# Attention over the first query block: key, value and probability buffers without the zero padding block, with matching semaphore counts and PE hook order

A Trainium2 kernel in raw Bass, reviewed for correctness before it was run.

## The reference

~~~python
import jax, jax.numpy as jnp
from jax import lax
import numpy as np
D_MODEL = 1024
BATCH = 1
SEQ = 512
DEPTH = 1
D_CONV = D_MODEL
CONV_WIDTH = 3
HEAD_DIM = 64
N_HEADS = D_MODEL // HEAD_DIM
N_KV_HEADS = N_HEADS // 8
GROUP = N_HEADS // N_KV_HEADS
WINDOW = 128
BLOCK = 128
N_BUCKETS = 32
MAX_DISTANCE = 128
D_FF = 4 * D_MODEL
EPS = 1e-6
NEG_INF = -1e30
Q_COLS = N_HEADS * HEAD_DIM
KV_COLS = N_KV_HEADS * HEAD_DIM
IN_COLS = 3 * D_CONV + Q_COLS + 2 * KV_COLS + 2 * D_MODEL
SPLITS = (D_CONV, 2 * D_CONV, 3 * D_CONV,
          3 * D_CONV + Q_COLS,
          3 * D_CONV + Q_COLS + KV_COLS,
          3 * D_CONV + Q_COLS + 2 * KV_COLS,
          3 * D_CONV + Q_COLS + 2 * KV_COLS + D_MODEL)
kernel_name = "hybrid_conv_swa_gated_block"
def rmsnorm(x, g):
    xf = x.astype(jnp.float32)
    y = xf * lax.rsqrt(jnp.mean(xf * xf, axis=-1, keepdims=True) + EPS)
    return (y * g.astype(jnp.float32)).astype(x.dtype)
def t5_causal_bucket(dist):
    n = np.maximum(dist, 0)
    max_exact = N_BUCKETS // 2
    ratio = np.log(np.maximum(n, max_exact).astype(np.float32) / max_exact) / np.log(MAX_DISTANCE / max_exact)
    large = max_exact + (ratio * (N_BUCKETS - max_exact)).astype(np.int32)
    large = np.minimum(large, N_BUCKETS - 1)
    return np.where(n < max_exact, n, large).astype(np.int32)
def short_conv(u, w):
    c = u.shape[-1]
    return lax.conv_general_dilated(
        u, w[:, None, :].astype(u.dtype), window_strides=(1,),
        padding=[(CONV_WIDTH - 1, 0)],
        dimension_numbers=("NWC", "WIO", "NWC"),
        feature_group_count=c)
def sliding_window_attention(q, k, v, sinks, rel_bias):
    b, t = q.shape[0], q.shape[1]
    nb = t // BLOCK
    qb = q.reshape(b, nb, BLOCK, N_KV_HEADS, GROUP, HEAD_DIM)
    pad = ((0, 0), (BLOCK, 0), (0, 0), (0, 0))
    kp = jnp.pad(k, pad).reshape(b, nb + 1, BLOCK, N_KV_HEADS, HEAD_DIM)
    vp = jnp.pad(v, pad).reshape(b, nb + 1, BLOCK, N_KV_HEADS, HEAD_DIM)
    kb = jnp.concatenate([kp[:, :-1], kp[:, 1:]], axis=2)
    vb = jnp.concatenate([vp[:, :-1], vp[:, 1:]], axis=2)
    s = jnp.einsum("bnqkgd,bnskd->bnkgqs", qb, kb).astype(jnp.float32) * (HEAD_DIM ** -0.5)
    qi = np.arange(BLOCK)[:, None]
    kj = np.arange(2 * BLOCK)[None, :]
    dist = qi + BLOCK - kj
    in_window = (dist >= 0) & (dist < WINDOW)
    bias = rel_bias.astype(jnp.float32)[t5_causal_bucket(dist)]
    bias = jnp.transpose(bias, (2, 0, 1)).reshape(N_KV_HEADS, GROUP, BLOCK, 2 * BLOCK)
    key_pos = np.arange(nb)[:, None] * BLOCK + kj - BLOCK
    mask = in_window[None] & (key_pos >= 0)[:, None, :]
    s = jnp.where(mask[:, None, None], s + bias, NEG_INF)
    sink = jnp.broadcast_to(sinks.astype(jnp.float32).reshape(N_KV_HEADS, GROUP, 1, 1),
                            s.shape[:-1] + (1,))
    p = jax.nn.softmax(jnp.concatenate([s, sink], axis=-1), axis=-1)[..., :-1]
    o = jnp.einsum("bnkgqs,bnskd->bnqkgd", p.astype(vb.dtype), vb)
    return o.reshape(b, t, N_HEADS * HEAD_DIM)
def setup_inputs(seed: int = 0) -> dict:
    key = jax.random.key(seed)
    ks = jax.random.split(key, 14)
    f32 = jnp.float32
    nrm = lambda k, shape, scale: jax.random.normal(k, shape, f32) * scale
    return {
        "x": nrm(ks[0], (BATCH, SEQ, D_MODEL), 1.0),
        "attn_norm_g": 1.0 + nrm(ks[1], (DEPTH, D_MODEL), 0.05),
        "w_in": nrm(ks[2], (DEPTH, D_MODEL, IN_COLS), D_MODEL ** -0.5),
        "conv_w": nrm(ks[3], (DEPTH, CONV_WIDTH, D_CONV), CONV_WIDTH ** -0.5),
        "w_conv_out": nrm(ks[4], (DEPTH, D_CONV, D_MODEL), D_CONV ** -0.5),
        "attn_sinks": nrm(ks[5], (DEPTH, N_HEADS), 0.5),
        "rel_bias": nrm(ks[6], (N_BUCKETS, N_HEADS), 0.5),
        "w_attn_out": nrm(ks[7], (DEPTH, Q_COLS, D_MODEL), Q_COLS ** -0.5),
        "w_o": nrm(ks[8], (DEPTH, D_MODEL, D_MODEL), D_MODEL ** -0.5),
        "mlp_norm_g": 1.0 + nrm(ks[9], (DEPTH, D_MODEL), 0.05),
        "w_up": nrm(ks[10], (DEPTH, D_MODEL, D_FF), D_MODEL ** -0.5),
        "w_down": nrm(ks[11], (DEPTH, D_FF, D_MODEL), D_FF ** -0.5),
        "final_norm_g": 1.0 + nrm(ks[12], (D_MODEL,), 0.05),
    }
def reference(x, attn_norm_g, w_in, conv_w, w_conv_out, attn_sinks, rel_bias, w_attn_out, w_o,
              mlp_norm_g, w_up, w_down, final_norm_g):
    b, t, _ = x.shape
    for l in range(DEPTH):
        h = rmsnorm(x, attn_norm_g[l])
        proj = h @ w_in[l]
        u_b, u_c, u_x, q, k, v, g_conv, g_attn = jnp.split(proj, SPLITS, axis=-1)
        y_conv = (u_b * short_conv(u_c * u_x, conv_w[l])) @ w_conv_out[l]
        attn = sliding_window_attention(
            q.reshape(b, t, N_HEADS, HEAD_DIM),
            k.reshape(b, t, N_KV_HEADS, HEAD_DIM),
            v.reshape(b, t, N_KV_HEADS, HEAD_DIM),
            attn_sinks[l], rel_bias)
        y_attn = attn @ w_attn_out[l]
        mixed = jax.nn.sigmoid(g_conv) * y_conv + jax.nn.sigmoid(g_attn) * y_attn
        x = x + mixed @ w_o[l]
        h2 = rmsnorm(x, mlp_norm_g[l])
        x = x + jnp.square(jax.nn.relu(h2 @ w_up[l])) @ w_down[l]
    return rmsnorm(x, final_norm_g)
_drawn_inputs = setup_inputs
def setup_inputs(seed=0):
    import zlib
    import numpy as np
    out = dict(_drawn_inputs(seed))
    spreads = {}
    factors = {'attn_sinks': 8.0}
    for name, (base, spread) in spreads.items():
        noise = np.random.default_rng([zlib.crc32(name.encode()), seed]).standard_normal(out[name].shape)
        drawn = base * np.exp(spread * noise) if base else spread * noise
        out[name] = __import__('jax').numpy.asarray(drawn.astype(out[name].dtype))
    for name, factor in factors.items():
        out[name] = (out[name] * factor).astype(out[name].dtype)
    return out
~~~

## The kernel before

This version passed the check below.

Parts that the change does not touch are left out, as marked.

~~~python
from contextlib import ExitStack
import numpy as np
import concourse.bass as bass
from concourse import mybir
F32 = mybir.dt.float32
F32R = mybir.dt.float32r
ALU = mybir.AluOpType
ACT = mybir.ActivationFunctionType
P = 128
D = 1024
T = 512
KT = D // P
TB = T // P
HEADS, KV, HD = 16, 2, 64
QUADS = 4
WINDOW, BUCKETS, MAX_DIST = 128, 32, 128
FF = 4 * D
EPS, NEG = 1e-6, -1e30
SCALE = HD ** -0.5
COL_B, COL_C, COL_X, COL_Q = 0, D, 2 * D, 3 * D
COL_KV = 4 * D
COL_GC = COL_KV + 2 * KV * HD
COL_GA = COL_GC + D
SC = 256
S_KV, S_Q = 0, 1
S_MIX = S_Q + 4
S_OUT = S_MIX + 3 * 4
S_WO = S_OUT + 4 * 4
S_MLP = S_WO + 4
STRIPS = S_MLP + 8 * 4
# ... lines 31 to 54 left out
KINDS = (["kv"] + ["q"] * 4 + ["c", "x", "b"] * 4 + ["gc", "co", "ga", "ao"] * 4 + ["up"] * 16)
FREES = {"kv": "DA", "q": "DA", "c": "AA", "x": "DD", "b": "DD", "gc": "AA", "co": "DD", "ga": "AA",
# ... lines 57 to 66 left out
    def __init__(self, reg, first, end):
        self.reg, self.first, self.end = reg, first, end
def at(f, x, step, it):
    if isinstance(it, int):
        return f(x + step * it)
    v = [f(x + step * i) for i in range(it.first, it.end)]
    slope = v[1] - v[0]
    assert all(b - a == slope for a, b in zip(v, v[1:]))
    return it.reg * slope + (v[0] - slope * it.first)
def index(it):
    return it if isinstance(it, int) else it.reg
def first_of(it):
    return it if isinstance(it, int) else it.first
def build(nc, x, attn_norm_g, w_in, conv_w, w_conv_out, attn_sinks, rel_bias, w_attn_out, w_o,
          mlp_norm_g, w_up, w_down, final_norm_g, out):
    ctx = ExitStack()
    with ctx:
        base = -(-nc.sbuf_base // 64) * 64
        top = [base]
# ... lines 86 to 93 left out
        h = place("h", [P, 2, KT, T], F32R)
        qa_at = top[0]
        qa = place("qa", [P, KT, T])
        y = place("y", [P, KT, T])
        mix = place("mix", [P, 2, KT, T], F32R, offset=qa_at)
        hid = place("hid", [P, 2, KT, T], F32R, offset=qa_at)
        one_at = top[0]
        bias = place("bias", [P, HEADS, 2 * P])
        qs = place("qs", [P, KT, 2, P], F32R)
        khi = place("khi", [P, KV, P + T], F32R)
        vnat = place("vnat", [P, TB + 1, KV * HD])
        xn = place("xn", [P, TB, D], offset=one_at)
        ysplit = place("ysplit", [P, 2, KT, T], F32R, offset=one_at)
        top[0] = max(top[0], one_at + 4 * 2 * KT * T)
        two_at = top[0]
        klo = place("klo", [P, KV, P + T], F32R)
        pr = place("pr", [P, 2, 4, 2 * P])
        pt = place("pt", [P, 2, 2, 4 * P], F32R)
        vs = place("vs", [P, 2, KV, 2, HD], F32R)
        pv_low = place("pv_low", [HD, T])
        asplit = place("asplit", [P, 2, KT, T], F32R, offset=two_at)
        res = place("res", [P, TB, D], offset=two_at)
        gfin = place("gfin", [P, D], offset=two_at + 4 * TB * D)
        top[0] = max(top[0], two_at + 4 * 2 * KT * T)
        ta = place("ta", [P, 2, T])
# ... lines 119 to 140 left out
        bias_rows = nc.dram_tensor("bias_rows", (HEADS, 3 * P), F32)
        bank = [ctx.enter_context(nc.psum_tensor(f"bank{i}", [P, T], F32)) for i in range(8)]
        B_SC, B_PT, B_PV, B_VT = 2, 4, 6, 7
        def sem(name):
            return ctx.enter_context(nc.semaphore(name))
# ... lines 146 to 182 left out
        def f32(ap):
            return ap.bitcast(F32)
        def cols(start, size):
            return bass.ds(start, size)
        block = ctx.enter_context(nc.Block())
        @block.sync
        def _(sp):
            def load_chunk(c, step, it, src):
                its = [it] if isinstance(it, int) else range(it.first, it.end)
                backs = [raw_back(c + step * i) for i in its]
# ... lines 193 to 196 left out
                dst = raw[n][:, :].rearrange("p (k n) -> p k n", k=src.shape[1])
                sp.dma_start(dst, src).then_inc(raw_in[n], 16)
            def load_t(s, step, it, w, col):
                v = w.rearrange("(k p) n -> p k n", p=P)
# ... lines 201 to 244 left out
        def _(pool):
# ... lines 246 to 253 left out
            pool.dma_start(sink[:, :], bass.AP(attn_sinks.tensor, 0, [[0, P], [1, HEADS]])).then_inc(table_in, 16)
            g.memset(ext[:, :], NEG).then_inc(ext_step, 1)
            pool.wait_ge(table_in, 16 * 2)
            pool.wait_ge(ext_step, 1)
            bucket = t5_bucket(np.arange(WINDOW))
            for b in range(BUCKETS):
                dist = np.flatnonzero(bucket == b)
                m0, n = 2 * P - 1 - int(dist[-1]), len(dist)
                g.tensor_copy(ext[:, m0:m0 + n], rbt[:, b:b + 1].to_broadcast([HEADS, n])).then_inc(ext_step, 1)
            for t in (f32(khi[:, :, 0:P]), f32(klo[:, :, 0:P]), pr[:, :, :, 0:P], vnat[:, 0, :],
                      tz[:, :, 0:2]):
                g.memset(t, 0.0).then_inc(zeroed, 1)
        N_ZEROED = 5
        @block.tensor
        def _(pe):
            mm = nc.tensor.matmul
            def transposed_strip(s, step, it, t, tstep, rhs, hooks={}, k_wait=None,
                                 bank_wait=None, by_chunk=False):
                first = first_of(it)
                w = wgt[weight_slot(s + step * first)][:, :, :].rearrange("p c (k n) -> p c k n", k=KT)
                quarters = [(j, e) for j in range(2) for e in range(2)]
                if by_chunk:
                    quarters = [(j, e) for e, j in quarters]
                for q, (j, e) in enumerate(quarters):
                    if e == 0 and t + tstep * first > 0:
                        who = FREES[KINDS[t - 1 + tstep * first]][j]
                        wait(pe, (free_act if who == "A" else free_dve)[j],
                             at(lambda v: frees(who, j, v), t - 1, tstep, it))
                    if e == 0 and bank_wait:
                        bank_wait(j)
                    if j == 0:
                        wait(pe, lo_ready, at(lambda v: 2 * v + e + 1, s, step, it))
                    for k in range(4 * e, 4 * e + 4):
                        if j == 0 and k_wait:
                            k_wait(k)
                        wh = w[:, 0, k, j * P:(j + 1) * P]
# ... lines 290 to 293 left out
                    if e == 1:
                        last.then_inc(half_ready[j], 1)
                    for f in hooks.get(q, ()):
                        f()
            def row_strip(s, step, it, m, ch, kh, lhs, k_wait=None, hooks={}):
                w = wgt[weight_slot(s + step * first_of(it))][:, :, :].rearrange("p c (k n) -> p c k n", k=4)
                for b in range(TB):
# ... lines 301 to 303 left out
                    for kk in range(4):
                        k = 4 * kh + kk
                        if b == 0 and kk % 2 == 0:
                            wait(pe, lo_ready, at(lambda v: 2 * v + kk // 2 + 1, s, step, it))
                        if b == 0 and k_wait:
                            k_wait(k)
                        lh = lhs[:, 0, k, b * P:(b + 1) * P]
# ... lines 311 to 314 left out
                        if k == KT - 1:
                            last.then_inc(row_ready, 1)
                        elif kk == 3 and b == TB - 1:
                            last.then_inc(row_part, 1)
                    for f in hooks.get(b, ()):
                        f()
            def scores(n, qd):
                if qd == 0:
                    pe.wait_ge(free_dve[0], 1)
                    pe.wait_ge(zeroed, N_ZEROED)
                    wait(pe, qs_ready, 2 * n + 2)
                wait(pe, logits, 4 * n + qd)
                for i in range(4):
                    head = 4 * qd + i
                    acc = bank[B_SC + i // 2][:, 256 * (i % 2):256 * (i % 2) + 256]
                    q = qs[:, head // 2, head % 2, :]
                    kg = head // (HEADS // KV)
                    mm(acc, q, khi[:, kg, cols(n * P, 2 * P)], start=True, stop=False)
                    last = mm(acc, q, klo[:, kg, cols(n * P, 2 * P)], start=False, stop=True)
                last.then_inc(qk_ready, 1)
            def transpose_probs(n, qd):
                wait(pe, p_ready, 4 * n + (qd + 1))
                wait(pe, pt_ready, 8 * n + 2 * qd)
                for kb in range(2):
                    for i in range(4):
                        c = 2 * (i % 2) + i // 2
                        last = nc.tensor.transpose(bank[B_PT + kb][:, c * P:(c + 1) * P],
                                                   pr[:, qd % 2, i, kb * P:(kb + 1) * P], ident[:, :])
                    last.then_inc(t_ready, 1)
            def values(n, qd):
                wait(pe, pt_ready, 8 * n + (2 * qd + 2))
                if qd == 0:
                    wait(pe, vs_ready, n + 1)
                wait(pe, pv_out, 4 * n + qd)
                kg = qd // 2
                steps = [(kb, part) for kb in range(2) for part in range(2)]
                for e, (kb, part) in enumerate(steps):
                    last = mm(bank[B_PV][:, :], vs[:, kb, kg, :, :].rearrange("p a d -> p (a d)"), pt[:, part, kb, :],
                              start=(e == 0), stop=(e == len(steps) - 1))
                last.then_inc(pv_ready, 1)
            def x_transpose(b, k):
                return nc.tensor.transpose(bank[k][:, b * P:(b + 1) * P], xn[:, b, k * P:(k + 1) * P], ident[:, :])
            pe.wait_ge(ident_step, 3)
            for b in range(TB):
                pe.wait_ge(xn_ready, b + 1)
# ... lines 360 to 373 left out
            def value_transposes():
                pe.wait_ge(free_act[1], 1)
                for b in range(TB):
                    last = nc.tensor.transpose(bank[B_VT][:, b * P:(b + 1) * P], ty[:, 1, b * P:(b + 1) * P],
                                               ident[:, :])
                last.then_inc(vt_done, 1)
            with pe.Fori(0, 2) as i:
                it = Pass(i, 0, 2)
                transposed_strip(S_Q, 2, it, 1, 2, h)
                transposed_strip(S_Q + 1, 2, it, 2, 2, h)
            value_transposes()
            def mixer_block(n, it, before):
                def on(f, m, qd):
                    return lambda: f(m, qd)
                prev = before is not None
                transposed_strip(S_MIX, 3, it, 5, 3, h, hooks={
                    1: ([on(values, before, 2)] if prev else []) + [on(scores, n, 0)],
                    2: [on(transpose_probs, before, 3)] if prev else []})
                transposed_strip(S_MIX + 1, 3, it, 6, 3, h, hooks={
                    0: ([on(values, before, 3)] if prev else []) + [on(scores, n, 1)],
                    2: [on(transpose_probs, n, 0)],
                    3: [on(scores, n, 2)]})
                transposed_strip(S_MIX + 2, 3, it, 7, 3, h, hooks={
                    0: [on(values, n, 0)],
                    1: [on(transpose_probs, n, 1)],
                    2: [on(scores, n, 3)],
                    3: [on(values, n, 1), on(transpose_probs, n, 2)]})
# ... lines 401 to 403 left out
            def branch_group(it, hooks={}):
                transposed_strip(S_OUT, 4, it, 17, 4, h, hooks=hooks)
                transposed_strip(S_OUT + 1, 4, it, 18, 4, ysplit,
                                 k_wait=lambda k: pe.wait_ge(sp_ready, k // 4 + 1) if k % 4 == 0 else None)
                transposed_strip(S_OUT + 2, 4, it, 19, 4, h)
                transposed_strip(S_OUT + 3, 4, it, 20, 4, asplit,
                                 k_wait=lambda k: pe.wait_ge(sp_ready, k // 4 + 3) if k % 4 == 0 else None)
            branch_group(0, {1: [lambda: values(3, 2), lambda: transpose_probs(3, 3)], 3: [lambda: values(3, 3)]})
            with pe.Fori(1, 4) as j:
                branch_group(Pass(j, 1, 4))
            def residual_transposes(b, ch):
# ... lines 415 to 419 left out
                for f in range(4):
                    last = nc.tensor.transpose(bank[4 + f][:, b * P:(b + 1) * P],
                                               res[:, b, 512 * ch + f * P:512 * ch + (f + 1) * P], ident[:, :])
                last.then_inc(rt_ready, 1)
            def rt(b, ch):
                return lambda: residual_transposes(b, ch)
# ... lines 426 to 429 left out
            def mlp_quarter(it, hooks={}):
                for u in range(4):
                    transposed_strip(S_MLP + u, 8, it, 33 + u, 4, h, hooks=hooks if u == 0 else {},
                                     by_chunk=isinstance(it, int) and u == 0,
                                     k_wait=lambda k: pe.wait_ge(h2_ready, k + 1) if u == 0 else None,
                                     bank_wait=lambda j: pe.wait_ge(row_free, index(it) * 8 + (5 + j))
                                     if u == 0 else None)
                for u in range(4):
                    row_strip(S_MLP + 4 + u, 8, it, index(it) + 1, u // 2, u % 2, hid,
                              k_wait=lambda k: pe.wait_ge(hid_ready, index(it) * 8 + (k + 1)) if u < 2 else None)
            mlp_quarter(0, {0: [rt(3, 1)]})
            with pe.Fori(1, 4) as i:
                mlp_quarter(Pass(i, 1, 4))
        @block.scalar
        def _(act):
# ... lines 445 to 456 left out
            def hi_chunks(s, step=0, it=0):
                s1 = s + step * first_of(it)
                for e in range(2):
# ... lines 460 to 463 left out
                    a(wgt[weight_slot(s1)][:, 0, 1024 * e:1024 * e + 1024], raw[raw_slot(c1)][:, :],
                      ACT.Copy).then_inc(hi_ready, 1)
            act.dma_start(prow[0:KT, :], attn_norm_g.rearrange("a (k p) -> (a k) p", p=P)).then_inc(rows_in, 16)
            act.dma_start(prow[KT:2 * KT, :], mlp_norm_g.rearrange("a (k p) -> (a k) p", p=P)).then_inc(rows_in, 16)
# ... lines 468 to 476 left out
            hi_chunks(S_KV)
            act.wait_ge(par_ready, 1)
            act.wait_ge(xt_ready, TB)
            for k in range(KT):
                a(h[:, 0, k, :], bank[k][:, :], ACT.Copy, scale=pcol[:, g1 + k:g1 + k + 1]).then_inc(h_hi, 1)
            hi_chunks(S_Q)
            act.wait_ge(half_ready[0], 1)
            for kg in range(KV):
                for up in range(2):
                    a(khi[HD * up:HD * up + HD, kg, P:P + T], bank[0][HD * kg:HD * kg + HD, :], ACT.Copy,
                      scale=SCALE).then_inc(k_hi, 1)
            act.wait_ge(half_ready[1], 1)
            a(ty[:, 1, :], bank[1][:, :], ACT.Copy).then_inc(free_act[1], 1)
            with act.Fori(0, 2) as i:
                for e in range(2):
                    hi_chunks(S_Q + 1 + e, 2, Pass(i, 0, 2))
                    act.wait_ge(half_ready[1], i * 2 + (2 + e))
                    a(qa[:, cols(i * 4 + (2 * e + 1), 1), :], bank[1][:, :].rearrange("p (a n) -> p a n", a=1),
                      ACT.Copy).then_inc(free_act[1], 1)
            def stage_queries(n):
                wait(act, qk_ready, 4 * n)
                act.wait_ge(free_dve[0], frees("D", 0, S_MIX - 1))
                act.wait_ge(free_act[1], frees("A", 1, S_MIX - 1))
                for par in range(2):
                    half = slice(HD * par, HD * par + HD)
                    a(qs[half, :, par, ::-1], qa[half, :, cols(n * P, P)], ACT.Copy).then_inc(qs_hi, 1)
            def stage_values(n):
                if isinstance(n, int):
                    act.wait_ge(v_ready, 1)
                    act.wait_ge(zeroed, N_ZEROED)
                wait(act, pv_ready, 4 * n)
                a(vs[:, :, :, 0, :], vnat[:, cols(n, 2), :].rearrange("p b (g d) -> p b g d", g=KV),
                  ACT.Copy).then_inc(vs_hi, 1)
            def exponentials(n, qd, first):
                wait(act, shift_ready, 4 * n + (qd + 1))
                lo = P if first else 0
                for i in range(4):
                    v = pr[:, qd % 2, i, lo:2 * P]
                    a(v, v, ACT.Exp, bias=neg_m[:, qd % 2, i:i + 1], accum_out=den[:, qd % 2, i:i + 1])
                a(snk_d[:, qd % 2, :], snk_d[:, qd % 2, :], ACT.Exp).then_inc(exp_ready, 1)
            def probs_hi(n, qd):
                wait(act, pv_ready, 4 * n + qd)
                for kb in range(2):
                    wait(act, t_ready, 8 * n + (2 * qd + kb + 1))
                    a(pt[:, 0, kb, :], bank[B_PT + kb][:, :], ACT.Copy).then_inc(pt_hi, 1)
            def lo_share(n, qd):
                wait(act, pv_ready, 4 * n + (qd + 1))
                a(pv_low[:, :], bank[B_PV][HD:2 * HD, :], ACT.Copy).then_inc(low_out, 1)
            def mixer_block(n, it, before):
                if before is not None:
                    probs_hi(before, 2)
                stage_queries(n)
                hi_chunks(S_MIX + 1, 3, it)
                if before is not None:
                    lo_share(before, 2)
                for j in range(2):
                    act.wait_ge(half_ready[j], at(lambda v: v + 1, 5, 3, it))
                    a(ta[:, j, :], bank[j][:, :], ACT.Copy).then_inc(free_act[j], 1)
                    if j == 0 and before is not None:
                        probs_hi(before, 3)
                hi_chunks(S_MIX + 2, 3, it)
                if before is not None:
                    lo_share(before, 3)
                exponentials(n, 0, before is None)
                stage_values(n)
                exponentials(n, 1, before is None)
                probs_hi(n, 0)
                hi_chunks(S_MIX + 3, 3, it)
                exponentials(n, 2, before is None)
                lo_share(n, 0)
                probs_hi(n, 1)
                lo_share(n, 1)
                exponentials(n, 3, before is None)
            mixer_block(0, 0, None)
            with act.Fori(1, TB) as n:
                mixer_block(n, Pass(n, 1, TB), n - 1)
            def split(dst, src, e):
                a(dst[:, 0, 4 * e:4 * e + 4, :], src[:, 4 * e:4 * e + 4, :], ACT.Copy).then_inc(sp_hi, 1)
            def gate(j, t, it):
                used = at(lambda v: frees("D", j, v - 1), t, 4, it)
                act.wait_ge(half_ready[j], at(lambda v: v + 1, t, 4, it))
                act.wait_ge(free_dve[j], used)
                a(ta[:, j, :], bank[j][:, :], ACT.Sigmoid).then_inc(free_act[j], 1)
            def branch_group(it, first):
# ... lines 561 to 585 left out
                for j in range(2):
                    act.wait_ge(mix_f, index(it) * 2 + (j + 1))
                    a(mix[:, 0, cols(index(it) * 2 + j, 1), :], ty[:, j:j + 1, :], ACT.Copy).then_inc(mix_hi, 1)
            branch_group(0, True)
            with act.Fori(1, 4) as j:
                branch_group(Pass(j, 1, 4), False)
            a(rms3[:, 1, 0:1], eps[:, :], ACT.Sqrt)
            def norm_hi(ch):
                act.wait_ge(rt_ready, TB * (ch + 1))
                for f in range(4):
                    k = 4 * ch + f
                    a(h[:, 0, k, :], bank[4 + f][:, :], ACT.Copy, scale=pcol[:, g2 + k:g2 + k + 1]).then_inc(h2_hi, 1)
            hi_chunks(S_WO + 1)
            act.wait_ge(half_ready[1], transposed_before(S_WO))
# ... lines 600 to 605 left out
            norm_hi(1)
            def mlp_quarter(it, first=False, last=False):
                for u in range(4):
                    hi_chunks(S_MLP + u + 1, 8, it)
                    for j in range(2):
                        act.wait_ge(half_ready[j], at(lambda v: v + 1, 33 + u, 4, it))
                        a(ta[:, j, :], bank[j][:, :], ACT.Relu).then_inc(free_act[j], 1)
                        act.wait_ge(sqr, index(it) * 8 + (2 * u + j + 1))
                        a(hid[:, 0, 2 * u + j, :], ty[:, j, :], ACT.Copy).then_inc(hid_hi, 1)
                    if first and u == 0:
                        for b in range(TB):
                            act.wait_ge(ss2_ready, b) if b else None
                            a(scratch, res[:, b, :], ACT.Square, accum_out=ss2[:, b:b + 1]).then_inc(ss2_ready, 1)
                for u in range(4):
# ... lines 620 to 629 left out
                    if last and u == 3:
                        act.wait_ge(root3_part, 1)
                        for b in range(TB):
# ... lines 633 to 639 left out
                            act.wait_ge(fin_step, b + 1)
                            a(res[:, b, 0:512], res[:, b, 0:512], ACT.Copy, scale=rms3[:, 2, b:b + 1]).then_inc(out_left, 1)
            mlp_quarter(0, first=True)
            with act.Fori(1, 3) as i:
# ... lines 644 to 646 left out
        def _(dve):
            v = nc.vector
            def lo_chunks(s, step=0, it=0):
                s1 = s + step * first_of(it)
                for e in range(2):
                    wait(dve, hi_ready, at(lambda w: 2 * w + e + 1, s, step, it))
                    w = wgt[weight_slot(s1)]
                    v.tensor_tensor(w[:, 1, 1024 * e:1024 * e + 1024], raw[raw_slot(2 * s1 + e)][:, :],
                                    f32(w[:, 0, 1024 * e:1024 * e + 1024]), ALU.subtract).then_inc(lo_ready, 1)
            for b in range(TB):
                dve.wait_ge(root_done, b + 1)
                v.reciprocal(rms[:, 1, b:b + 1], rms[:, 0, b:b + 1]).then_inc(rms_step, 1)
                dve.wait_ge(rms_step, b + 1)
                v.tensor_scalar(xn[:, b, :], xn[:, b, :], rms[:, 1, b:b + 1], None, ALU.mult).then_inc(xn_ready, 1)
                if b == 1:
                    dve.wait_ge(par_t, 1)
                    v.tensor_copy(pcol[:, :], bank[KT - 1][:, 0:5 * KT]).then_inc(par_ready, 1)
            lo_chunks(S_KV)
            for k in range(KT):
                dve.wait_ge(h_hi, k + 1)
                v.scalar_tensor_tensor(out=h[:, 1, k, :], in0=bank[k][:, :], scalar=pcol[:, g1 + k:g1 + k + 1],
                                       in1=f32(h[:, 0, k, :]), op0=ALU.mult, op1=ALU.subtract).then_inc(h_ready, 1)
            lo_chunks(S_Q)
            for kg in range(KV):
                src = slice(HD * kg, HD * kg + HD)
                dve.wait_ge(k_hi, 2 * kg + 2)
                for up in range(2):
                    i = v.scalar_tensor_tensor(out=klo[HD * up:HD * up + HD, kg, P:P + T], in0=bank[0][src, :],
                                               scalar=SCALE, in1=f32(khi[src, kg, P:P + T]), op0=ALU.mult,
                                               op1=ALU.subtract)
            i.then_inc(free_dve[0], 1)
            with dve.Fori(0, 2) as i:
                for e in range(2):
                    lo_chunks(S_Q + 1 + e, 2, Pass(i, 0, 2))
                    dve.wait_ge(half_ready[0], i * 2 + (2 + e))
                    v.tensor_copy(qa[:, cols(i * 4 + 2 * e, 1), :], bank[0][:, :].rearrange("p (a n) -> p a n", a=1)
                                  ).then_inc(free_dve[0], 1)
            dve.wait_ge(vt_done, 1)
            v.tensor_copy(vnat[:, 1:TB + 1, :], bank[B_VT][:, :].rearrange("p (b n) -> p b n", b=TB)).then_inc(v_ready, 1)
            def stage_queries(n):
                for par in range(2):
                    half, other = slice(HD * par, HD * par + HD), slice(HD - HD * par, 2 * HD - HD * par)
                    wait(dve, qs_hi, 2 * n + (par + 1))
                    v.tensor_tensor(qs[other, :, par, ::-1], qa[half, :, cols(n * P, P)], f32(qs[half, :, par, ::-1]),
                                    ALU.subtract).then_inc(qs_ready, 1)
            def stage_values(n):
                wait(dve, vs_hi, n + 1)
                for kb in range(2):
                    i = v.tensor_tensor(vs[:, kb, :, 1, :],
                                        vnat[:, cols(n + kb, 1), :].rearrange("p b (g d) -> p (b g) d", g=KV),
                                        f32(vs[:, kb, :, 0, :]), ALU.subtract)
                i.then_inc(vs_ready, 1)
            def add_bias(n, qd, first):
                wait_apart(dve, qk_ready, 4 * n + (qd + 1))
                lo = P if first else 0
                for i in range(4):
                    head = 4 * qd + i
                    i_ = v.tensor_tensor_reduce(
                        out=pr[:, qd % 2, i, lo:2 * P], in0=bank[B_SC + i // 2][:, 256 * (i % 2) + lo:256 * (i % 2) + 256],
                        in1=bias[:, head, lo:2 * P], scale=1.0, scalar=sink[:, head:head + 1], op0=ALU.add,
                        op1=ALU.max, accum_out=top_m[:, qd % 2, i:i + 1])
                i_.then_inc(logits, 1)
                wait(dve, logits, 4 * n + (qd + 1))
                v.tensor_scalar(neg_m[:, qd % 2, :], top_m[:, qd % 2, :], -1.0, None, ALU.mult)
                v.tensor_tensor(snk_d[:, qd % 2, :], sink[:, 4 * qd:4 * qd + 4], top_m[:, qd % 2, :],
                                ALU.subtract).then_inc(shift_ready, 1)
            def normalise(n, qd, first):
                s = qd % 2
                wait(dve, exp_ready, 4 * n + (qd + 1))
                v.tensor_tensor(tot[:, s, :], den[:, s, :], snk_d[:, s, :], ALU.add).then_inc(tot_ready, 1)
                wait(dve, tot_ready, 4 * n + (qd + 1))
                v.reciprocal(rec[:, s, :], tot[:, s, :]).then_inc(rec_ready, 1)
                wait(dve, rec_ready, 4 * n + (qd + 1))
                lo = P if first else 0
                for i in range(4):
                    w = pr[:, s, i, lo:2 * P]
                    i_ = v.tensor_scalar(w, w, rec[:, s, i:i + 1], None, ALU.mult)
                i_.then_inc(p_ready, 1)
            def probs_lo(n, qd):
                for kb in range(2):
                    wait(dve, pt_hi, 8 * n + (2 * qd + kb + 1))
                    v.tensor_tensor(pt[:, 1, kb, :], bank[B_PT + kb][:, :], f32(pt[:, 0, kb, :]),
                                    ALU.subtract).then_inc(pt_ready, 1)
            def attention_out(n, qd):
                wait_apart(dve, low_out, 4 * n + (qd + 1))
                for par in range(2):
                    hi, lo = (t[0:HD, 256 * par:256 * par + 256].rearrange("p (a n) -> p a n", a=2)[:, :, ::-1]
                              for t in (bank[B_PV], pv_low))
                    i = v.tensor_tensor(qa[HD * par:HD * par + HD, 2 * qd:2 * qd + 2, cols(n * P, P)], hi, lo, ALU.add)
                i.then_inc(pv_out, 1)
            def conv(n, it, j):
                dve.wait_ge(half_ready[j], at(lambda w: w + 1, 6, 3, it))
                dve.wait_ge(free_act[j], at(lambda w: frees("A", j, w), 5, 3, it))
                v.tensor_tensor(tz[:, j, 2:T + 2], bank[j][:, :], ta[:, j, :], ALU.mult).then_inc(free_dve[j], 1)
                dve.wait_ge(free_dve[j], at(lambda w: frees("D", j, w), 6, 3, it))
                def tap(i):
                    return pcol[:, cols(n * 2 + (j + (2 + i) * KT), 1)]
                v.tensor_scalar(ty[:, j, :], tz[:, j, 2:T + 2], tap(2), None, ALU.mult).then_inc(conv1, 1)
                for i in (1, 0):
                    dve.wait_ge(conv1, n * 6 + (3 * j + 2 - i))
                    v.scalar_tensor_tensor(out=ty[:, j, :], in0=tz[:, j, i:T + i], scalar=tap(i), in1=ty[:, j, :],
                                           op0=ALU.mult, op1=ALU.add).then_inc(conv1, 1)
            def conv_gate(n, it, j):
                dve.wait_ge(half_ready[j], at(lambda w: w + 1, 7, 3, it))
                wait(dve, conv1, n * 6 + (3 * j + 3))
                v.tensor_tensor(y[:, cols(n * 2 + j, 1), :], bank[j][:, :].rearrange("p (a n) -> p a n", a=1),
                                ty[:, j:j + 1, :], ALU.mult).then_inc(free_dve[j], 1)
            def mixer_block(n, it, before):
                first = before is None
                if not first:
                    probs_lo(before, 2)
                stage_queries(n)
                lo_chunks(S_MIX + 1, 3, it)
                if not first:
                    attention_out(before, 2)
                add_bias(n, 0, first)
                if not first:
                    probs_lo(before, 3)
                lo_chunks(S_MIX + 2, 3, it)
                if not first:
                    attention_out(before, 3)
                add_bias(n, 1, first)
                normalise(n, 0, first)
                stage_values(n)
                conv(n, it, 0)
                probs_lo(n, 0)
                conv(n, it, 1)
                add_bias(n, 2, first)
                normalise(n, 1, first)
                lo_chunks(S_MIX + 3, 3, it)
                attention_out(n, 0)
                conv_gate(n, it, 0)
                probs_lo(n, 1)
                normalise(n, 2, first)
                add_bias(n, 3, first)
                conv_gate(n, it, 1)
                attention_out(n, 1)
                normalise(n, 3, first)
            dve.wait_ge(bias_in, 16)
            dve.wait_ge(zeroed, N_ZEROED)
            mixer_block(0, 0, None)
            with dve.Fori(1, TB) as n:
                mixer_block(n, Pass(n, 1, TB), n - 1)
            def split(dst, src, e, done):
                dve.wait_ge(sp_hi, done + 1)
                v.tensor_tensor(dst[:, 1, 4 * e:4 * e + 4, :], src[:, 4 * e:4 * e + 4, :],
                                f32(dst[:, 0, 4 * e:4 * e + 4, :]), ALU.subtract).then_inc(sp_ready, 1)
            def branch_group(it, first):
                i = index(it)
# ... lines 796 to 808 left out
                for j in range(2):
                    dve.wait_ge(half_ready[j], at(lambda w: w + 1, 18, 4, it))
                    dve.wait_ge(free_act[j], at(lambda w: frees("A", j, w), 17, 4, it))
                    v.tensor_tensor(tz[:, j, 0:T], bank[j][:, :], ta[:, j, :], ALU.mult).then_inc(free_dve[j], 1)
                lo_chunks(S_OUT + 3, 4, it)
                lo_chunks(S_OUT + 4, 4, it)
                for j in range(2):
                    dve.wait_ge(half_ready[j], at(lambda w: w + 1, 20, 4, it))
                    dve.wait_ge(free_act[j], at(lambda w: frees("A", j, w), 19, 4, it))
                    v.tensor_tensor(ty[:, j, :], bank[j][:, :], ta[:, j, :], ALU.mult).then_inc(free_dve[j], 1)
                    dve.wait_ge(free_dve[j], at(lambda w: frees("D", j, w), 20, 4, it))
                    v.tensor_tensor(ty[:, j, :], ty[:, j, :], tz[:, j, 0:T], ALU.add).then_inc(mix_f, 1)
                    dve.wait_ge(mix_f, i * 2 + (j + 1))
                    dve.wait_ge(mix_hi, i * 2 + (j + 1))
                    v.tensor_tensor(mix[:, 1, cols(i * 2 + j, 1), :], ty[:, j:j + 1, :],
                                    f32(mix[:, 0, cols(i * 2 + j, 1), :]), ALU.subtract).then_inc(mix_ready, 1)
            branch_group(0, True)
            with dve.Fori(1, 4) as j:
                branch_group(Pass(j, 1, 4), False)
            def norm_lo(ch):
                for f in range(4):
                    k = 4 * ch + f
                    dve.wait_ge(h2_hi, k + 1)
                    v.scalar_tensor_tensor(out=h[:, 1, k, :], in0=bank[4 + f][:, :], scalar=pcol[:, g2 + k:g2 + k + 1],
                                           in1=f32(h[:, 0, k, :]), op0=ALU.mult, op1=ALU.subtract).then_inc(h2_ready, 1)
            def add_mixers(ch):
                for b in range(TB):
                    dve.wait_ge(row_ready, 4 * ch + b + 1)
                    r = res[:, b, 512 * ch:512 * ch + 512]
                    v.tensor_tensor(r, bank[4 + b if ch == 0 else b][:, :], r, ALU.add).then_inc(row_free, 1)
            lo_chunks(S_WO + 1)
            dve.wait_ge(res_in, 32)
# ... lines 841 to 847 left out
            def add_mlp(i, ch, b):
                wait(dve, row_ready, i * 8 + (8 + 4 * ch + b + 1))
                r = res[:, b, 512 * ch:512 * ch + 512]
                v.scalar_tensor_tensor(out=r, in0=bank[4 + b if ch == 0 else b][:, :], scalar=rr2[:, 1, b:b + 1],
                                       in1=r, op0=ALU.mult, op1=ALU.add).then_inc(row_free, 1)
            def final_norm(b):
                dve.wait_ge(root3_done, b + 1)
# ... lines 855 to 857 left out
                v.scalar_tensor_tensor(out=r, in0=r, scalar=rms3[:, 2, b:b + 1], in1=gfin[:, 512:D],
                                       op0=ALU.mult, op1=ALU.mult).then_inc(out_right, 1)
            def mlp_quarter(it, first=False, last=False):
                i = index(it)
                for u in range(4):
# ... lines 863 to 893 left out
INPUTS = ["x", "attn_norm_g", "w_in", "conv_w", "w_conv_out", "attn_sinks", "rel_bias", "w_attn_out", "w_o",
          "mlp_norm_g", "w_up", "w_down", "final_norm_g"]
def kernel(**inputs):
# ... lines 897 to 900 left out
    for name in INPUTS:
        v = np.ascontiguousarray(inputs[name])
        arrays[f"in_{name}"] = v
        t = nc.dram_tensor(f"in_{name}", v.shape, mybir.dt.from_np(v.dtype), kind="ExternalInput").ap()
        drop = name in ("x", "w_in", "w_conv_out", "w_attn_out", "w_o", "w_up", "w_down")
        args.append(t.rearrange("a b c -> (a b) c") if drop else t)
    result = nc.dram_tensor("out_0", (1, T, D), F32, kind="ExternalOutput").ap()
# ... lines 908 to 911 left out
~~~

## The change

The first query block has no earlier keys, so the change removes the zero block in front of `khi`, `klo` and `vnat` and the memsets that filled it and the left half of `pr`. A helper, `keys_of`, tells each stage which key blocks exist, so block 0 computes scores, transposes, splits and values for one key block only. Where one step stands in for two, the semaphore rises by 2, so later waits keep their numbers. The first scores of a block also move one quarter later on the PE, ahead of the transposes of the previous block.

~~~diff
--- before.py
+++ after.py
@@ -72,8 +72,10 @@
     v = [f(x + step * i) for i in range(it.first, it.end)]
     slope = v[1] - v[0]
     assert all(b - a == slope for a, b in zip(v, v[1:]))
     return it.reg * slope + (v[0] - slope * it.first)
+def keys_of(n):
+    return ((1,), P) if isinstance(n, int) and n == 0 else ((0, 1), 0)
 def index(it):
     return it if isinstance(it, int) else it.reg
 def first_of(it):
     return it if isinstance(it, int) else it.first
@@ -99,15 +101,15 @@
         hid = place("hid", [P, 2, KT, T], F32R, offset=qa_at)
         one_at = top[0]
         bias = place("bias", [P, HEADS, 2 * P])
         qs = place("qs", [P, KT, 2, P], F32R)
-        khi = place("khi", [P, KV, P + T], F32R)
-        vnat = place("vnat", [P, TB + 1, KV * HD])
+        khi = place("khi", [P, KV, T], F32R)
+        vnat = place("vnat", [P, TB, KV * HD])
         xn = place("xn", [P, TB, D], offset=one_at)
         ysplit = place("ysplit", [P, 2, KT, T], F32R, offset=one_at)
         top[0] = max(top[0], one_at + 4 * 2 * KT * T)
         two_at = top[0]
-        klo = place("klo", [P, KV, P + T], F32R)
+        klo = place("klo", [P, KV, T], F32R)
         pr = place("pr", [P, 2, 4, 2 * P])
         pt = place("pt", [P, 2, 2, 4 * P], F32R)
         vs = place("vs", [P, 2, KV, 2, HD], F32R)
         pv_low = place("pv_low", [HD, T])
@@ -259,12 +261,9 @@
             for b in range(BUCKETS):
                 dist = np.flatnonzero(bucket == b)
                 m0, n = 2 * P - 1 - int(dist[-1]), len(dist)
                 g.tensor_copy(ext[:, m0:m0 + n], rbt[:, b:b + 1].to_broadcast([HEADS, n])).then_inc(ext_step, 1)
-            for t in (f32(khi[:, :, 0:P]), f32(klo[:, :, 0:P]), pr[:, :, :, 0:P], vnat[:, 0, :],
-                      tz[:, :, 0:2]):
-                g.memset(t, 0.0).then_inc(zeroed, 1)
-        N_ZEROED = 5
+            g.memset(tz[:, :, 0:2], 0.0).then_inc(zeroed, 1)
         @block.tensor
         def _(pe):
             mm = nc.tensor.matmul
             def transposed_strip(s, step, it, t, tstep, rhs, hooks={}, k_wait=None,
@@ -320,35 +319,37 @@
                         f()
             def scores(n, qd):
                 if qd == 0:
                     pe.wait_ge(free_dve[0], 1)
-                    pe.wait_ge(zeroed, N_ZEROED)
                     wait(pe, qs_ready, 2 * n + 2)
                 wait(pe, logits, 4 * n + qd)
+                kbs, lo = keys_of(n)
+                keys = cols((n + kbs[0] - 1) * P, len(kbs) * P)
                 for i in range(4):
                     head = 4 * qd + i
-                    acc = bank[B_SC + i // 2][:, 256 * (i % 2):256 * (i % 2) + 256]
+                    acc = bank[B_SC + i // 2][:, 256 * (i % 2) + lo:256 * (i % 2) + 256]
                     q = qs[:, head // 2, head % 2, :]
                     kg = head // (HEADS // KV)
-                    mm(acc, q, khi[:, kg, cols(n * P, 2 * P)], start=True, stop=False)
-                    last = mm(acc, q, klo[:, kg, cols(n * P, 2 * P)], start=False, stop=True)
+                    mm(acc, q, khi[:, kg, keys], start=True, stop=False)
+                    last = mm(acc, q, klo[:, kg, keys], start=False, stop=True)
                 last.then_inc(qk_ready, 1)
             def transpose_probs(n, qd):
                 wait(pe, p_ready, 4 * n + (qd + 1))
                 wait(pe, pt_ready, 8 * n + 2 * qd)
-                for kb in range(2):
+                kbs, _ = keys_of(n)
+                for kb in kbs:
                     for i in range(4):
                         c = 2 * (i % 2) + i // 2
                         last = nc.tensor.transpose(bank[B_PT + kb][:, c * P:(c + 1) * P],
                                                    pr[:, qd % 2, i, kb * P:(kb + 1) * P], ident[:, :])
-                    last.then_inc(t_ready, 1)
+                    last.then_inc(t_ready, 2 // len(kbs))
             def values(n, qd):
                 wait(pe, pt_ready, 8 * n + (2 * qd + 2))
                 if qd == 0:
                     wait(pe, vs_ready, n + 1)
                 wait(pe, pv_out, 4 * n + qd)
                 kg = qd // 2
-                steps = [(kb, part) for kb in range(2) for part in range(2)]
+                steps = [(kb, part) for kb in keys_of(n)[0] for part in range(2)]
                 for e, (kb, part) in enumerate(steps):
                     last = mm(bank[B_PV][:, :], vs[:, kb, kg, :, :].rearrange("p a d -> p (a d)"), pt[:, part, kb, :],
                               start=(e == 0), stop=(e == len(steps) - 1))
                 last.then_inc(pv_ready, 1)
@@ -386,10 +387,10 @@
                 def on(f, m, qd):
                     return lambda: f(m, qd)
                 prev = before is not None
                 transposed_strip(S_MIX, 3, it, 5, 3, h, hooks={
-                    1: ([on(values, before, 2)] if prev else []) + [on(scores, n, 0)],
-                    2: [on(transpose_probs, before, 3)] if prev else []})
+                    1: [on(values, before, 2)] if prev else [],
+                    2: [on(scores, n, 0)] + ([on(transpose_probs, before, 3)] if prev else [])})
                 transposed_strip(S_MIX + 1, 3, it, 6, 3, h, hooks={
                     0: ([on(values, before, 3)] if prev else []) + [on(scores, n, 1)],
                     2: [on(transpose_probs, n, 0)],
                     3: [on(scores, n, 2)]})
@@ -482,9 +483,9 @@
             hi_chunks(S_Q)
             act.wait_ge(half_ready[0], 1)
             for kg in range(KV):
                 for up in range(2):
-                    a(khi[HD * up:HD * up + HD, kg, P:P + T], bank[0][HD * kg:HD * kg + HD, :], ACT.Copy,
+                    a(khi[HD * up:HD * up + HD, kg, :], bank[0][HD * kg:HD * kg + HD, :], ACT.Copy,
                       scale=SCALE).then_inc(k_hi, 1)
             act.wait_ge(half_ready[1], 1)
             a(ty[:, 1, :], bank[1][:, :], ACT.Copy).then_inc(free_act[1], 1)
             with act.Fori(0, 2) as i:
@@ -502,24 +503,26 @@
                     a(qs[half, :, par, ::-1], qa[half, :, cols(n * P, P)], ACT.Copy).then_inc(qs_hi, 1)
             def stage_values(n):
                 if isinstance(n, int):
                     act.wait_ge(v_ready, 1)
-                    act.wait_ge(zeroed, N_ZEROED)
                 wait(act, pv_ready, 4 * n)
-                a(vs[:, :, :, 0, :], vnat[:, cols(n, 2), :].rearrange("p b (g d) -> p b g d", g=KV),
+                kbs, _ = keys_of(n)
+                blocks = cols(n + kbs[0] - 1, len(kbs))
+                a(vs[:, kbs[0]:2, :, 0, :], vnat[:, blocks, :].rearrange("p b (g d) -> p b g d", g=KV),
                   ACT.Copy).then_inc(vs_hi, 1)
-            def exponentials(n, qd, first):
+            def exponentials(n, qd):
                 wait(act, shift_ready, 4 * n + (qd + 1))
-                lo = P if first else 0
+                _, lo = keys_of(n)
                 for i in range(4):
                     v = pr[:, qd % 2, i, lo:2 * P]
                     a(v, v, ACT.Exp, bias=neg_m[:, qd % 2, i:i + 1], accum_out=den[:, qd % 2, i:i + 1])
                 a(snk_d[:, qd % 2, :], snk_d[:, qd % 2, :], ACT.Exp).then_inc(exp_ready, 1)
             def probs_hi(n, qd):
                 wait(act, pv_ready, 4 * n + qd)
-                for kb in range(2):
+                kbs, _ = keys_of(n)
+                for kb in kbs:
                     wait(act, t_ready, 8 * n + (2 * qd + kb + 1))
-                    a(pt[:, 0, kb, :], bank[B_PT + kb][:, :], ACT.Copy).then_inc(pt_hi, 1)
+                    a(pt[:, 0, kb, :], bank[B_PT + kb][:, :], ACT.Copy).then_inc(pt_hi, 2 // len(kbs))
             def lo_share(n, qd):
                 wait(act, pv_ready, 4 * n + (qd + 1))
                 a(pv_low[:, :], bank[B_PV][HD:2 * HD, :], ACT.Copy).then_inc(low_out, 1)
             def mixer_block(n, it, before):
@@ -536,18 +539,18 @@
                         probs_hi(before, 3)
                 hi_chunks(S_MIX + 2, 3, it)
                 if before is not None:
                     lo_share(before, 3)
-                exponentials(n, 0, before is None)
+                exponentials(n, 0)
                 stage_values(n)
-                exponentials(n, 1, before is None)
+                exponentials(n, 1)
                 probs_hi(n, 0)
                 hi_chunks(S_MIX + 3, 3, it)
-                exponentials(n, 2, before is None)
+                exponentials(n, 2)
                 lo_share(n, 0)
                 probs_hi(n, 1)
                 lo_share(n, 1)
-                exponentials(n, 3, before is None)
+                exponentials(n, 3)
             mixer_block(0, 0, None)
             with act.Fori(1, TB) as n:
                 mixer_block(n, Pass(n, 1, TB), n - 1)
             def split(dst, src, e):
@@ -670,10 +673,10 @@
             for kg in range(KV):
                 src = slice(HD * kg, HD * kg + HD)
                 dve.wait_ge(k_hi, 2 * kg + 2)
                 for up in range(2):
-                    i = v.scalar_tensor_tensor(out=klo[HD * up:HD * up + HD, kg, P:P + T], in0=bank[0][src, :],
-                                               scalar=SCALE, in1=f32(khi[src, kg, P:P + T]), op0=ALU.mult,
+                    i = v.scalar_tensor_tensor(out=klo[HD * up:HD * up + HD, kg, :], in0=bank[0][src, :],
+                                               scalar=SCALE, in1=f32(khi[src, kg, :]), op0=ALU.mult,
                                                op1=ALU.subtract)
             i.then_inc(free_dve[0], 1)
             with dve.Fori(0, 2) as i:
                 for e in range(2):
@@ -681,25 +684,25 @@
                     dve.wait_ge(half_ready[0], i * 2 + (2 + e))
                     v.tensor_copy(qa[:, cols(i * 4 + 2 * e, 1), :], bank[0][:, :].rearrange("p (a n) -> p a n", a=1)
                                   ).then_inc(free_dve[0], 1)
             dve.wait_ge(vt_done, 1)
-            v.tensor_copy(vnat[:, 1:TB + 1, :], bank[B_VT][:, :].rearrange("p (b n) -> p b n", b=TB)).then_inc(v_ready, 1)
+            v.tensor_copy(vnat[:, :, :], bank[B_VT][:, :].rearrange("p (b n) -> p b n", b=TB)).then_inc(v_ready, 1)
             def stage_queries(n):
                 for par in range(2):
                     half, other = slice(HD * par, HD * par + HD), slice(HD - HD * par, 2 * HD - HD * par)
                     wait(dve, qs_hi, 2 * n + (par + 1))
                     v.tensor_tensor(qs[other, :, par, ::-1], qa[half, :, cols(n * P, P)], f32(qs[half, :, par, ::-1]),
                                     ALU.subtract).then_inc(qs_ready, 1)
             def stage_values(n):
                 wait(dve, vs_hi, n + 1)
-                for kb in range(2):
+                for kb in keys_of(n)[0]:
                     i = v.tensor_tensor(vs[:, kb, :, 1, :],
-                                        vnat[:, cols(n + kb, 1), :].rearrange("p b (g d) -> p (b g) d", g=KV),
+                                        vnat[:, cols(n + kb - 1, 1), :].rearrange("p b (g d) -> p (b g) d", g=KV),
                                         f32(vs[:, kb, :, 0, :]), ALU.subtract)
                 i.then_inc(vs_ready, 1)
-            def add_bias(n, qd, first):
+            def add_bias(n, qd):
                 wait_apart(dve, qk_ready, 4 * n + (qd + 1))
-                lo = P if first else 0
+                _, lo = keys_of(n)
                 for i in range(4):
                     head = 4 * qd + i
                     i_ = v.tensor_tensor_reduce(
                         out=pr[:, qd % 2, i, lo:2 * P], in0=bank[B_SC + i // 2][:, 256 * (i % 2) + lo:256 * (i % 2) + 256],
@@ -709,25 +712,26 @@
                 wait(dve, logits, 4 * n + (qd + 1))
                 v.tensor_scalar(neg_m[:, qd % 2, :], top_m[:, qd % 2, :], -1.0, None, ALU.mult)
                 v.tensor_tensor(snk_d[:, qd % 2, :], sink[:, 4 * qd:4 * qd + 4], top_m[:, qd % 2, :],
                                 ALU.subtract).then_inc(shift_ready, 1)
-            def normalise(n, qd, first):
+            def normalise(n, qd):
                 s = qd % 2
                 wait(dve, exp_ready, 4 * n + (qd + 1))
                 v.tensor_tensor(tot[:, s, :], den[:, s, :], snk_d[:, s, :], ALU.add).then_inc(tot_ready, 1)
                 wait(dve, tot_ready, 4 * n + (qd + 1))
                 v.reciprocal(rec[:, s, :], tot[:, s, :]).then_inc(rec_ready, 1)
                 wait(dve, rec_ready, 4 * n + (qd + 1))
-                lo = P if first else 0
+                _, lo = keys_of(n)
                 for i in range(4):
                     w = pr[:, s, i, lo:2 * P]
                     i_ = v.tensor_scalar(w, w, rec[:, s, i:i + 1], None, ALU.mult)
                 i_.then_inc(p_ready, 1)
             def probs_lo(n, qd):
-                for kb in range(2):
+                kbs, _ = keys_of(n)
+                for kb in kbs:
                     wait(dve, pt_hi, 8 * n + (2 * qd + kb + 1))
                     v.tensor_tensor(pt[:, 1, kb, :], bank[B_PT + kb][:, :], f32(pt[:, 0, kb, :]),
-                                    ALU.subtract).then_inc(pt_ready, 1)
+                                    ALU.subtract).then_inc(pt_ready, 2 // len(kbs))
             def attention_out(n, qd):
                 wait_apart(dve, low_out, 4 * n + (qd + 1))
                 for par in range(2):
                     hi, lo = (t[0:HD, 256 * par:256 * par + 256].rearrange("p (a n) -> p a n", a=2)[:, :, ::-1]
@@ -758,33 +762,33 @@
                 stage_queries(n)
                 lo_chunks(S_MIX + 1, 3, it)
                 if not first:
                     attention_out(before, 2)
-                add_bias(n, 0, first)
+                add_bias(n, 0)
                 if not first:
                     probs_lo(before, 3)
                 lo_chunks(S_MIX + 2, 3, it)
                 if not first:
                     attention_out(before, 3)
-                add_bias(n, 1, first)
-                normalise(n, 0, first)
+                add_bias(n, 1)
+                normalise(n, 0)
                 stage_values(n)
                 conv(n, it, 0)
                 probs_lo(n, 0)
                 conv(n, it, 1)
-                add_bias(n, 2, first)
-                normalise(n, 1, first)
+                add_bias(n, 2)
+                normalise(n, 1)
                 lo_chunks(S_MIX + 3, 3, it)
                 attention_out(n, 0)
                 conv_gate(n, it, 0)
                 probs_lo(n, 1)
-                normalise(n, 2, first)
-                add_bias(n, 3, first)
+                normalise(n, 2)
+                add_bias(n, 3)
                 conv_gate(n, it, 1)
                 attention_out(n, 1)
-                normalise(n, 3, first)
+                normalise(n, 3)
             dve.wait_ge(bias_in, 16)
-            dve.wait_ge(zeroed, N_ZEROED)
+            dve.wait_ge(zeroed, 1)
             mixer_block(0, 0, None)
             with dve.Fori(1, TB) as n:
                 mixer_block(n, Pass(n, 1, TB), n - 1)
             def split(dst, src, e, done):
~~~

## The check

The check is the build for the chip, then a run in the instruction-level simulator with its race detector on. The run must end, and the outputs must be finite and agree with the reference within bounds. The ways it can end:

A. it passes
B. a data race: two accesses to the same memory (SBUF, PSUM or DRAM) that nothing orders, a PSUM bank conflict among them
C. a semaphore race: a wait that different increments can meet, or an increment or clear that is not ordered with a wait and can change what the wait sees
D. deadlock or hang: instructions wait on each other for ever, whether the build finds the cycle, the simulator stops, or the run times out
E. NaN or inf turns up in an output or on the way
F. wrong values: finite, but they differ from the reference by more than the check allows
G. a read of memory that was never written or still holds another tile's data, or an access out of bounds
H. the build refuses the kernel: no space, an operand or instruction that the hardware rules do not allow, or a check of the builder such as low-precision accumulation
I. the chip stops the program with an error

## The review, before the run

**Least trusted place: `keys_of(n)` when `n` is the previous block inside a loop.** It returns `((1,), P)` only for `isinstance(n, int) and n == 0`. Block 0 is not finished in the peeled `mixer_block(0, 0, None)`. Its quads 2 and 3 are finished in the first trip of `mixer_block(n, Pass(n, 1, TB), n - 1)`. There `before` is a register expression whose runtime value is 0, so `keys_of(before)` gives `((0, 1), 0)`. Python emits one loop body, so trip n=1 treats block 0 as having two key blocks.

Trip n=1, with before = 0:
- **`probs_hi(before, 2)`**: the peeled `transpose_probs(0, 2)` wrote only bank 5 and raised `t_ready` to 6. The kb=0 wait is for 5, so it passes. ACT copies bank 4 into `pt[:, 0, 0, :]`. Bank 4 still holds transposed `xn` from the start, which is finite but not probabilities. `probs_lo` adds its low part, and `pt_ready` becomes 6.
- **`values(before, 2)`**: waits are `pt_ready` 6, `pv_out` 2 and a `vs_ready` value already met. Its steps include kb=0, so it multiplies by `vs[:, 0, 1, :, :]`. `stage_values(0)` wrote only `vs[:, 1:2, :, 0, :]` on ACT and kb=1 on DVE. `stage_values(1)` fills kb=0 only after `pv_ready` 4, which is after this read. No shown line writes `vs[:, 0]` earlier.
- **`transpose_probs(before, 3)`**: for kb=0 it reads `pr[:, 1, i, 0:128]`. `add_bias(0, 1)` and `add_bias(0, 3)` wrote only from column `lo = P`. The memset of `pr[:, :, :, 0:P]` that used to cover these columns is deleted.

The old code survived this body because `pr`'s left half and `vnat`'s block 0 were zero. Padding made the generic two-block path correct for block 0, and removing it requires peeling these tail stages as well.

Aliasing does not rescue it in the visible layout. `xn` takes 16384 bytes at `one_at`, all inside `bias`. `pr` and `vs` lie past `two_at = one_at + 32768`. `asplit` and `res` cover that area only later. The simulator therefore has NaN in both places. The NaN enters bank 6 at `values(0, 2)`, then `pv_low`, `qa` for heads 8–15 of tokens 0–127, and `asplit`. The attention projection carries it into the output. Even with stale finite data there, the result would be wrong.

**Checked and found safe**
- Counts: `t_ready`, `pt_hi` and `pt_ready` gain 2 per quad on either path, so the 8-per-block waits hold. The mix of +2 (quads 0 and 1, and for `t_ready` also quad 2) and +1+1 (the rest) never leaves a wait short.
- Indices for current `n`: block 0 keys start at 0 with length 128. Loop keys start at `(n-1)*P` with length 256 and end by 512. `vnat` blocks are n-1 and n.
- Int tail: `values(3, 2)`, `transpose_probs(3, 3)` and `values(3, 3)` get both blocks correctly, since 3 != 0.
- `values(0, 0)` and `values(0, 1)`: two matmuls with correct `start` and `stop`.
- `zeroed` is now 1, and DVE waits for it before `conv` reads `tz[:, :, 0:2]`. PE and ACT no longer read anything that a memset counted by `zeroed` fills.
- Moved `scores(n, 0)`: DVE needs it for `add_bias(n, 0)`, before `probs_lo(before, 3)`. PE issues it in the same hook, ahead of `transpose_probs(before, 3)`, whose waits are already met. `values(before, 3)` comes in the next strip. No cycle found.
- `vs` reuse: stage writes wait for `pv_ready` 4n. `pr` reuse keeps the old ordering through `pt_hi`, and bank 4/5 reuse through `pt_ready`, so no new race is seen.
- Compute increments of 2 are unusual; a builder that allowed only 1 would refuse them. This is a small remaining doubt.

The fault is a read of unwritten SBUF. It should show as NaN, because nothing but the NaN fill marks those bytes.

Chances: A 4, B 2, C 2, D 2, E 64, F 6, G 16, H 3, I 1.

Forecast: E.

## The result

The version read memory that it had not written, or went out of bounds.

~~~text
RuntimeError: Attempt to read data for sbuf tensor vs_70 (id: 27) accessed memory that's uninitialized
~~~

## The repair

A later version passed the same check. Against the failing version:

~~~diff
--- before.py
+++ after.py
@@ -256,19 +256,21 @@
             pool.dma_start(sink[:, :], bass.AP(attn_sinks.tensor, 0, [[0, P], [1, HEADS]])).then_inc(table_in, 16)
             g.memset(ext[:, :], NEG).then_inc(ext_step, 1)
             pool.wait_ge(table_in, 16 * 2)
             pool.wait_ge(ext_step, 1)
             bucket = t5_bucket(np.arange(WINDOW))
             for b in range(BUCKETS):
                 dist = np.flatnonzero(bucket == b)
                 m0, n = 2 * P - 1 - int(dist[-1]), len(dist)
                 g.tensor_copy(ext[:, m0:m0 + n], rbt[:, b:b + 1].to_broadcast([HEADS, n])).then_inc(ext_step, 1)
-            g.memset(tz[:, :, 0:2], 0.0).then_inc(zeroed, 1)
+            for t in (pr[:, :, :, 0:P], f32(vs[:, 0, :, :, :]), tz[:, :, 0:2]):
+                g.memset(t, 0.0).then_inc(zeroed, 1)
+        N_ZEROED = 3
         @block.tensor
         def _(pe):
             mm = nc.tensor.matmul
             def transposed_strip(s, step, it, t, tstep, rhs, hooks={}, k_wait=None,
                                  bank_wait=None, by_chunk=False):
                 first = first_of(it)
                 w = wgt[weight_slot(s + step * first)][:, :, :].rearrange("p c (k n) -> p c k n", k=KT)
                 quarters = [(j, e) for j in range(2) for e in range(2)]
                 if by_chunk:
@@ -781,19 +783,19 @@
                 attention_out(n, 0)
                 conv_gate(n, it, 0)
                 probs_lo(n, 1)
                 normalise(n, 2)
                 add_bias(n, 3)
                 conv_gate(n, it, 1)
                 attention_out(n, 1)
                 normalise(n, 3)
             dve.wait_ge(bias_in, 16)
-            dve.wait_ge(zeroed, 1)
+            dve.wait_ge(zeroed, N_ZEROED)
             mixer_block(0, 0, None)
             with dve.Fori(1, TB) as n:
                 mixer_block(n, Pass(n, 1, TB), n - 1)
             def split(dst, src, e, done):
                 dve.wait_ge(sp_hi, done + 1)
                 v.tensor_tensor(dst[:, 1, 4 * e:4 * e + 4, :], src[:, 4 * e:4 * e + 4, :],
                                 f32(dst[:, 0, 4 * e:4 * e + 4, :]), ALU.subtract).then_inc(sp_ready, 1)
             def branch_group(it, first):
                 i = index(it)
~~~

## Which parts matter

Each of these was run through the same check:

- only the part of the repair at lines 265 to 265 (from `g.memset(tz[:, :, 0:2], 0.0).then_inc(zeroed, 1)`) of the failing version: failed with a data race ("RaceCondition: Single-core race (core 0) / READ(tz_76) without proper synchronization with prior op WRITE(tz_76) which is Pool instruction #46, but this READ is only synchronized with Pool instructions through #44. / Prior Instruction I-500 :  PL Memset out=[dt.float32@tz_76_set:[[1028, 128], [514, 2], [1, 2]]] mode=Const constant=0  update:S[zeroed]++1")

## Why

**The fault.** The change gives block 0 one key block through `keys_of`, which tests `isinstance(n, int) and n == 0`. Block 0 is not finished in the peeled `mixer_block(0, 0, None)`. Its last stages are emitted once inside the `Fori(1, TB)` loop with `before` equal to `n - 1`. There `before` is a register expression, so `keys_of(before)` returns `((0, 1), 0)`. In the first trip (n = 1, before = 0) block 0 is therefore treated as having two key blocks.

**Order of events up to the PE's read:**

1. The peeled block ends with `transpose_probs(0, 2)` on the one-block path, and `t_ready` reaches 6. `pt_hi` and `pt_ready` stand at 4.
2. In trip n = 1, `probs_hi(before, 2)` and `probs_lo(before, 2)` handle both key blocks and raise `pt_ready` to 6. For kb = 0 they read bank 4. In the code shown, bank 4 was last written by the transposes of `xn`, so it is written memory.
3. The quarter-1 hook of strip `S_MIX` runs `values(before, 2)`. Its waits are `pt_ready` 6 and `pv_out` 2, and both are met. Its first step is kb = 0, which reads `vs[:, 0, 1, :, :]`.

No shown line has written that part of `vs`. `stage_values(0)` wrote only `vs[:, kbs[0]:2, :, 0, :]` on ACT and kb = 1 on DVE, with `kbs` equal to `(1,)`. `stage_values(1)` waits for `pv_ready` 4, which `values(0, 3)` raises later. So the tool reports uninitialized memory in `vs_70`.

A second read of the same kind follows in quarter 2. `transpose_probs(before, 3)` reads `pr[:, 1, i, 0:P]`, while `add_bias` and `normalise` on block 0 wrote only from column P. The run stopped before reaching it.

The earlier version ran these two-block tail stages safely. It memset the left half of `pr` and block 0 of `vnat`, from which `vs` for kb = 0 became zero.

**The repair.** It does not peel the tail. It memsets `pr[:, :, :, 0:P]` and `f32(vs[:, 0, :, :, :])`.

The `vs` memset makes the reported read find written zeros. It also makes the result right, because zero times the stale but finite `pt` for quad 2 adds nothing. The `pr` memset covers the later transpose. This is a cure and does not merely silence the check.

By the code, only `pr[:, 1, :, 0:P]` and `vs[:, 0, 1]` need a memset, since the loop reads block 0 for quads 2 and 3 only. That narrower memset was not run.

**The wait.** The change to `dve.wait_ge(zeroed, N_ZEROED)` belongs with the memsets. The part run with the new memsets alone left the wait at 1. The first memset, of `pr`, meets that wait, while the `tz` memset now comes third. DVE's read of `tz` in `conv` was then a race: the tool names Pool #46 as the write and #44 as the last instruction ordered. With 3, the DVE semaphores that PE and ACT wait on also order their accesses to `pr` and `vs` behind the memsets.

The repair leaves alone the moved `scores(n, 0)`, the increments of `2 // len(kbs)` and the shifted indices of `khi`, `klo` and `vnat`. They passed with it and are not the cause.

**Not settled.** The tool message names neither an instruction nor a trip; the place comes from counting the code. The part run stopped on the race, so it does not show what the memsets alone do to the `vs` read.

## On a chip

The code says yes: `values(0, 2)` and `values(0, 3)` would add products with whatever bytes lie in `vs[:, 0, 1]` to heads 8–15 of tokens 0–127, and `values(0, 3)` would also use a `pt` made from the unwritten `pr[:, 1, :, 0:P]`. Nothing in the code would flag this, and the values would be wrong unless the `vs` bytes happen to be zero and the `pr` bytes finite, or the products happen to cancel. Nothing shown says what SBUF holds at the start of a kernel, and this was not run on a chip.

## The review in hindsight

The review found the cause but chose another letter, giving E 64 and G 16. The deciding step was correct: `keys_of(before)` sees a register, so trip n = 1 takes two key blocks for block 0, and `values(before, 2)` reads `vs[:, 0, 1, :, :]` before any write. It also put this ahead of the read of `pr`, which matches the tensor in the message.

The step that went wrong is "It should show as NaN, because nothing but the NaN fill marks those bytes." That assumed the simulator lets a read of unwritten SBUF through until a value is inspected. The run shows that it refuses this read of `vs` itself. The read precedes any output it could spoil, so once the cause was known to be an unwritten operand, G was the first failure.

Two smaller flaws are real. "removing it requires peeling these tail stages as well" is too strong, since the repair kept the loop and zeroed `pr` and `vs[:, 0]`. And `values(before, 2)` has no `vs_ready` wait to be "already met": that wait stands under `if qd == 0`.

## What to carry to other kernels

When a software-pipelined loop finishes the previous block's work, a special case for block 0 keyed on a Python int does not reach the first trip, where the block number is a register. Before deleting zero padding, list every stage that handles the first block, including those in the loop body, and check that each operand it reads holds the value meant for that block, or is finite and meets a zero; bytes merely written earlier, like bank 4 here, are not enough. When memsets that share a semaphore are added or reordered, raise the wait to the full count, or an earlier increment can let a reader pass too soon.
